# A change to a kernel

A Trainium2 kernel in Tile. Each change is traced through the code before it is run; then its result is given, and at the end why.

## The inputs

From the reference program:

~~~python
D_MODEL = 1024
BATCH = 1
SEQ = 512
DEPTH = 1
CHUNK = 64
Q_BLOCK = 128
N_MEM = 256
EPS = 1e-6
GLA_HEADS = 4
GLA_DK = D_MODEL // 16
GLA_DV = D_MODEL // 8
GLA_LOWRANK = 16
GLA_TAU = 16.0
FOX_HEADS = 8
FOX_DH = D_MODEL // 16
MEM_HEADS = 4
MEM_DH = D_MODEL // 8
D_FF = 4 * D_MODEL
N_BRANCH = 3
GLA_K = GLA_HEADS * GLA_DK
GLA_V = GLA_HEADS * GLA_DV
FOX_W = FOX_HEADS * FOX_DH
MEM_W = MEM_HEADS * MEM_DH
PROJ_SIZES = (GLA_K, GLA_K, GLA_V, GLA_V, GLA_LOWRANK, FOX_W, FOX_W, FOX_W, FOX_HEADS, MEM_W, N_BRANCH * D_MODEL)
D_IN = 2 * GLA_K + 2 * GLA_V + GLA_LOWRANK + 3 * FOX_W + FOX_HEADS + MEM_W + N_BRANCH * D_MODEL
kernel_name = "hybrid_gla_fox_memory_gated_block"
_drawn_inputs = setup_inputs
def setup_inputs(seed: int = 0) -> dict:
    key = jax.random.key(seed)
    ks = jax.random.split(key, 20)
    f32 = jnp.float32
    def nrm(k, shape, fan_in):
        return jax.random.normal(k, shape, f32) * (fan_in ** -0.5)
    def gain(k, shape):
        return 1.0 + 0.02 * jax.random.normal(k, shape, f32)
    L = DEPTH
    return {
        "x": jax.random.normal(ks[0], (BATCH, SEQ, D_MODEL), f32),
        "mem": jax.random.normal(ks[1], (BATCH, N_MEM, D_MODEL), f32),
        "g_mix": gain(ks[2], (L, D_MODEL)),
        "w_in": nrm(ks[3], (L, D_MODEL, D_IN), D_MODEL),
        "w_alpha_up": nrm(ks[4], (L, GLA_LOWRANK, GLA_K), GLA_LOWRANK),
        "b_alpha": 0.02 * jax.random.normal(ks[5], (L, GLA_K), f32),
        "b_forget": jax.random.uniform(ks[6], (L, FOX_HEADS), f32, 1.0, 5.0),
        "g_gla_head": gain(ks[7], (L, GLA_HEADS, GLA_DV)),
        "g_mem": gain(ks[8], (L, D_MODEL)),
        "w_mem_kv": nrm(ks[9], (L, D_MODEL, 2 * MEM_W), D_MODEL),
        "w_gla_o": nrm(ks[10], (L, GLA_V, D_MODEL), GLA_V),
        "w_fox_o": nrm(ks[11], (L, FOX_W, D_MODEL), FOX_W),
        "w_mem_o": nrm(ks[12], (L, MEM_W, D_MODEL), MEM_W),
        "w_out": nrm(ks[13], (L, D_MODEL, D_MODEL), D_MODEL),
        "g_ffn": gain(ks[14], (L, D_MODEL)),
        "w_ff1": nrm(ks[15], (L, D_MODEL, D_FF), D_MODEL),
        "w_ff2": nrm(ks[16], (L, D_FF, D_MODEL), D_FF),
        "g_final": gain(ks[17], (D_MODEL,)),
    }
def setup_inputs(seed=0):
    import zlib
    import numpy as np
    out = dict(_drawn_inputs(seed))
    spreads = {}
    factors = {'g_mix': 3.76,
     'b_alpha': 8.0,
     'g_gla_head': 23.076,
     'g_mem': 8.0,
     'g_ffn': 11.998,
     'g_final': 8.231}
    for name, (base, spread) in spreads.items():
        noise = np.random.default_rng([zlib.crc32(name.encode()), seed]).standard_normal(out[name].shape)
        drawn = base * np.exp(spread * noise) if base else spread * noise
        out[name] = __import__('jax').numpy.asarray(drawn.astype(out[name].dtype))
    for name, factor in factors.items():
        out[name] = (out[name] * factor).astype(out[name].dtype)
    return out
~~~

## The kernel

This version passes the check below. Parts that the changes do not touch are left out, as marked.

~~~python
from contextlib import ExitStack, contextmanager
from functools import partial
from itertools import chain, islice
import concourse.bass as bass
import concourse.tile as tile
from concourse import mybir
from concourse._compat import with_exitstack
F32 = mybir.dt.float32
F32R = mybir.dt.float32r
U8 = mybir.dt.uint8
BF16 = mybir.dt.bfloat16
AF = mybir.ActivationFunctionType
ALU = mybir.AluOpType
AX = mybir.AxisListType
P = 128
D = 1024
S = 512
M = 256
KT = D // P
NT = S // P
# ... lines 21 to 49 left out
def hybrid_block(ctx, tc, chunks, wst, memT, xT, xN, gffn, gfin, wup, cst, out):
    nc = tc.nc
    PSUM = bass.MemoryType.PSUM
    index = {c: i for i, c in enumerate(chunks)}
    uid = [0]
    def nm(s):
        uid[0] += 1
        return f"{s}_{uid[0]}"
    cp = ctx.enter_context(tc.tile_pool(name="const", bufs=1))
    wp = ctx.enter_context(tc.tile_pool(name="weights", bufs=3))
    pmm = ctx.enter_context(tc.tile_pool(name="pmm", bufs=4, space=PSUM))
    pa = ctx.enter_context(tc.tile_pool(name="pa", bufs=4, space=PSUM))
    dram = ctx.enter_context(tc.tile_pool(name="dram", bufs=1, space=bass.MemoryType.DRAM))
    def pool(name, side=None, bufs=1):
        return tc.tile_pool(name=name, bufs=bufs, side=side, reuse_waits="tile")
    def mmt(shape=None):
        return pmm.tile(shape or [P, 512], F32, tag="mm", name=nm("mm"))
    def at_(shape=None):
        return pa.tile(shape or [P, 512], F32, tag="a", name=nm("a"))
    def f(ap):
        return ap.bitcast(F32)
    cst_s = cp.tile([P, 6 * P], F32, name="cst_s")
    ones = cp.tile([P, P], F32, name="ones")
    mhalf = cp.tile([P, 8], F32, name="mhalf")
    cols_s = cp.tile([P, 24], F32, name="cols_s")
    msk_s = cp.tile([P, 2, P], U8, name="msk_s")
    wup_s = cp.tile([P, 264], F32R, name="wup_s")
    ident, tri, mids = (cst_s[:, i * P:(i + 1) * P] for i in range(3))
    cmask = cst_s[:, 5 * P:]
    gmix, ghead = cols_s[:, 0:8], cols_s[:, 16:20]
    def small(pool_, n, tag, name=None, bufs=1):
        return pool_.tile([P, LINE], F32, tag=tag, name=name or nm(tag), bufs=bufs)[:, :n]
    tsum = {(n, q): dram.tile([2 if 0 < q < 4 else 1, P, 1024], F32, name=f"T{n}_{q}") for q in range(5) for n in (1, 2, 3, 4)}
    def sum_ops():
        for n, src, add in ((1, "11", 0), (3, "12", 0), (1, "12", 1), (3, "22", 1), (2, 1, 0), (2, "22", 1), (4, 2, 0), (4, "21", 1)):
            for q in (0, 4, 1, 2, 3):
                i = index["F", q % 4, 0 if q else 1, src] if isinstance(src, str) else None
                yield tsum[n, q], tsum[src, q] if i is None else wst[i:i + (2 if 0 < q < 4 else 1)], add
    sums = [islice(sum_ops(), *x) for x in ((35,), (35, None))]
    late_on, merged, chunk_n, cast_now, low_now, hold = [], [None], [0], [None], [None], [None]
    def next_sum(after):
# ... lines 91 to 97 stand in the diff
                else:
                    d = nc.gpsimd.dma_start(to, src)
            tc.add_manual_dep(d.ins, after.name, mybir.DependencyInfo(mybir.DependencyClass.Sync, mybir.DependencyReason.DATA),
                              reason="pace")
    @contextmanager
    def in_order(*others):
        engines = (mybir.EngineType.DVE, mybir.EngineType.Activation, mybir.EngineType.SP, *others)
        traced = nc.cur_bb.bb.instructions
        last, behind = traced[-1], {}
        yield
        for i in traced[next(k for k in reversed(range(len(traced))) if traced[k] is last) + 1:]:
            if i.engine in engines:
                if i.engine in behind:
                    tc.add_manual_dep(i, behind[i.engine].name, mybir.DependencyInfo(
                        mybir.DependencyClass.NoSync, mybir.DependencyReason.DATA), reason="order")
                behind[i.engine] = i
    def load_w(key, eng=None):
        i = index[key]
        raw = wp.tile([P, 1024], F32, tag="raw", name=nm("raw"))
        (eng or nc.sync).dma_start(raw, wst[i])
        return raw
    def split_w(raw):
        hi = wp.tile([P, 1024], F32R, tag="hi", name=nm("whi"))
        lo = wp.tile([P, 1024], F32R, tag="lo", name=nm("wlo"))
        with tc.issue_after(hold[0]) if hold[0] is not None else ExitStack():
            cast = nc.scalar.copy(hi, raw)
        low_now[0] = nc.vector.tensor_tensor(lo, raw, f(hi), op=ALU.subtract).ins
        cast_now[0] = cast.ins
        next_sum(cast.ins)
        return hi, lo
    def get_w(key):
        return split_w(load_w(key))
    def mm3(ps, lh, ll, rh, rl, start, stop, on=False):
        nc.tensor.matmul(ps, lh, rh, start=start, stop=False, skip_group_check=on)
        nc.tensor.matmul(ps, lh, rl, start=False, stop=False, skip_group_check=on)
        nc.tensor.matmul(ps, ll, rh, start=False, stop=stop, skip_group_check=on)
    def gT(key, rhi, rlo, evac, n=S):
        hi, lo = (t.rearrange("p (k c) -> p k c", k=KT) for t in (get_w(key) if isinstance(key[0], str) else key))
        ps = mmt()
        for k in range(KT):
            mm3(ps[:, :n], hi[:, k, :], lo[:, k, :], rhi[:, k, :], rlo[:, k, :], k == 0, k == KT - 1)
            if k == KT - 1:
                evac(ps)
            yield
    def gN(keys, lhs, nt, mk, evac, tail=1, get=None):
# ... lines 143 to 145 left out
        for js in steps:
            ws = {j: [t.rearrange("p (k c) -> p k c", k=2) for t in (get or get_w)(keys[j])] for j in js}
            for t in range(nt):
                for j in js:
                    for kk in range(2):
                        k = 2 * j + kk
                        a, b = lhs(k, slice(t * P, (t + 1) * P))
                        mm3(pss[t], a, b, ws[j][0][:, kk, :], ws[j][1][:, kk, :], k == 0, k == 2 * n - 1)
                        if k == 2 * n - 1:
                            evac(t, pss[t])
# ... lines 156 to 160 left out
    def weave(steps, units, *gens, shares=None):
# ... lines 162 to 164 left out
        for i, st in enumerate(steps):
            st()
            due = units * sum(shares[:i + 1]) // sum(shares)
            while done < due and next(fill, fill) is not fill:
# ... lines 169 to 172 left out
    def split(hi, lo, src):
        nc.scalar.copy(hi, src)
        return nc.vector.tensor_tensor(lo, src, f(hi), op=ALU.subtract).ins
# ... lines 176 to 192 left out
    uhl = up.tile([P, 2, KT, S], F32R, tag="uhl", name="uhl")
# ... lines 194 to 198 left out
    gkT = [gp.tile([P, S], F32, name=f"gkT{j}") for j in range(2)]
    gqT = [gp.tile([P, S], F32, name=f"gqT{j}") for j in range(2)]
    gv = gp.tile([P, NT, 512], F32, name="gv")
    sg = [gp.tile([P, S], F32, name=f"sg{j}") for j in range(4)]
    ofh = [ofp.tile([P, S], F32R, name=f"ofh{j}") for j in range(4)]
    ofl = [ofp.tile([P, S], F32R, name=f"ofl{j}") for j in range(4)]
# ... lines 205 to 208 left out
    with pool("front") as fp:
# ... lines 210 to 213 left out
        xt = fp.tile([P, KT, S], F32, name="xt")
        pre = {}
        def lead(key, loads=1, parts=1, after=(None, None, None)):
# ... lines 217 to 219 left out
            for i in range(loads):
                sl = slice(i * 1024 // loads, (i + 1) * 1024 // loads)
                with behind(after[0]):
                    d = nc.sync.dma_start(raw[:, sl], wst[index[key]][:, sl]).ins
            for i in range(parts):
                sl = slice(i * 1024 // parts, (i + 1) * 1024 // parts)
                with behind(after[1]):
                    a = nc.scalar.copy(hi[:, sl], raw[:, sl]).ins
                with behind(after[2]):
                    v = nc.vector.tensor_tensor(lo[:, sl], raw[:, sl], f(hi[:, sl]), op=ALU.subtract).ins
                after = yield d, a, v
        def behind(ins):
            return tc.issue_after(ins) if ins is not None else ExitStack()
# ... lines 233 to 241 left out
        def mem_load(eng, j, end=0, after=None):
            n = 2 * M
            at = j and j * P * n + P * 24
            with behind(after):
                return eng.dma_start(mem_s[:, (3 - j) * n:(4 - j) * n + end],
                                     memT[at:at + P * (n + end)].rearrange("(p c) -> p c", p=P)).ins
        mem_load(nc.scalar, 0, 24)
        d = mem_load(nc.scalar, 1)
        with tc.issue_after(d):
            act = nc.scalar.activation(warm, warm, AF.Exp).ins
        vec, load = None, None
        for j in range(4):
            parts = None
            if j > 1:
                load = mem_load(nc.sync, j, after=load)
            for k in (2 * j, 2 * j + 1):
                with behind(act):
                    act = nc.scalar.mul(mxh[:, k, :], memr[:, KT - 1 - k, :], gmem[:, k:k + 1]).ins
                with behind(vec):
                    vec = nc.vector.scalar_tensor_tensor(mxl[:, k, :], memr[:, KT - 1 - k, :], gmem[:, k:k + 1], f(mxh[:, k, :]),
                                                         op0=ALU.mult, op1=ALU.subtract).ins
                if parts is None:
                    parts = lead(chunks[j], 1 if j else 2, 2, (load, act, vec))
                    load, act, vec = next(parts)
                else:
                    _, act, vec = parts.send((None, act, vec))
# ... lines 268 to 272 left out
        next(lead(chunks[4], after=(load, act, vec)))
# ... lines 274 to 276 left out
        def x_square(j):
            sq = fp.tile([P, 2, S], F32, tag="xsq", name=nm("xsq"), bufs=3)
# ... lines 279 to 282 left out
            sqs.append(sq)
# ... lines 284 to 351 left out
        run(islice(mv, 8))
        low = lead_w(chunks[7], vraws[1])
# ... lines 354 to 357 left out
        power = nc.gpsimd.tensor_tensor(rx, ms, mhalf[:, :NT], op=ALU.pow).ins
        tc.add_manual_dep(low().ins, power.name, mybir.DependencyInfo(mybir.DependencyClass.Sync, mybir.DependencyReason.DATA),
                          reason="rest")
        k_copies(range(4))
        run(islice(mv, 2))
# ... lines 363 to 389 left out
        run(islice(mv, 4))
# ... lines 391 to 419 left out
    with pool("fox") as xp:
        gaT = xp.tile([P, S], F32R, tag="oT", name="gaT")
        def ga_evac(ps):
            hold[0] = nc.scalar.activation(gaT, ps, AF.Identity, bias=cols_s[:, 20:21]).ins
            nc.vector.tensor_tensor(gaT[64:96], ps[64:96], f(gaT[64:96]), op=ALU.subtract)
        def proj(c, evac):
            return gT(("T", "w_in", c), uhi, ulo, evac)
# ... lines 427 to 436 left out
        def decay_logs():
# ... lines 438 to 444 left out
            e = nc.scalar.activation(ab, ab, AF.Exp, scale=-1.0).ins
            with tc.issue_after(e):
                for t in range(NT):
                    e = nc.scalar.activation(sg[t][:, :256], sg[t][:, :256], AF.Exp, scale=-1.0).ins
            with tc.issue_after(e):
                e = nc.scalar.activation(ab, ab, AF.Ln, bias=1.0).ins
# ... lines 451 to 481 left out
        def fox_pair(j):
            QK[j] = [xp.tile([P, S], F32R, tag=g, name=nm(g), bufs=2) for g in ("Qh", "Ql", "Kh", "Kl")]
            qh, ql, kh, kl = QK[j]
            def q_evac(ps):
                nc.scalar.mul(qh, ps, 0.125)
                pend.append(lambda: nc.vector.scalar_tensor_tensor(ql, ps, 0.125, f(qh), op0=ALU.mult, op1=ALU.subtract))
            def k_evac(ps):
                nc.scalar.copy(kh, ps)
                pend.append(lambda: nc.vector.tensor_tensor(kl, ps, f(kh), op=ALU.subtract))
# ... lines 491 to 493 left out
        def first_pair():
            evacs = fox_pair(0)
            ws = [[x.rearrange("p (k c) -> p k c", k=KT) for x in pre[chunks[n]]] for n in (8, 9)]
            pss = [mmt() for _ in range(2)]
            for k in range(KT):
                for u in (uhi, ulo):
                    if k == 0:
                        run(islice(mv, 1))
                    for w, ps in zip(ws, pss):
# ... lines 503 to 509 left out
            for w, ps, evac in zip(ws, pss, evacs):
                for k in range(KT):
                    nc.tensor.matmul(ps, w[1][:, k, :], uhi[:, k, :], start=False, stop=k == KT - 1)
                evac(ps)
        pend = []
        def low_parts(after=None):
            with tc.issue_after(after) if after is not None else ExitStack():
                for op in pend:
                    op()
            pend.clear()
        live, rows = {}, {}
# ... lines 521 to 579 left out
        def fox_values(h):
# ... lines 581 to 589 left out
            th = xp.tile([P, S], F32, tag="th", name=nm("th"))
            nc.scalar.copy(th[a], po[b])
            if e == 0:
                live["o"] = xp.tile([P, S], F32, tag="oT", name=nm("oT"))
            oT = live["o"]
            nc.vector.tensor_tensor(oT[a], po[a], th[a], op=ALU.add)
# ... lines 596 to 603 left out
        def v_chunks(c, evac):
            return gN([("N", "w_in", 2 * j, c) for j in range(4)], of(uhi, ulo), NT, mmt, evac)
# ... lines 606 to 609 left out
        run(islice(fv, 16))
        decay_sums()
        run(islice(fv, 4))
# ... lines 613 to 615 left out
        run(islice(fv, 5))
# ... lines 617 to 633 left out
        steps.append((V_, 7, 0))
# ... lines 635 to 639 left out
    mp = mst.enter_context(pool("merge", side="right"))
    acc = [mp.tile([P, D], F32, name=f"acc{t}") for t in range(NT)]
    ogp = mst.enter_context(pool("ogla", side="right"))
    xsp = mst.enter_context(pool("sums", side="right"))
    omst = ExitStack()
    omp = omst.enter_context(pool("omem", side="right"))
    omt = [omp.tile([P, 2, S], F32R, tag=f"om{j}", name=f"om{j}") for j in range(4)]
# ... lines 647 to 649 left out
    def outputs(wo, oh, ol, to):
        for c in range(2):
            ws = [[x.rearrange("p (k c) -> p k c", k=2) for x in get_w(("N", wo, 2 * j, 512 * c))] for j in range(2)]
            for t in range(NT):
                ps = mmt()
                sl = slice(t * P, t * P + P)
                for k in range(4):
                    mm3(ps, oh[k][:, sl], ol[k][:, sl], ws[k // 2][0][:, k % 2, :], ws[k // 2][1][:, k % 2, :], k == 0, k == 3)
                    if k == 3:
                        nc.scalar.copy(half_of(to[t], c), ps)
                    yield
    def gla_g(j, pool_, tag):
        def evac(ps):
            tt = pool_.tile([P, S], F32, tag=tag, name=nm("tt"))
            nc.scalar.activation(tt, ps, AF.Tanh, scale=0.5)
            nc.vector.scalar_tensor_tensor(sg[j], tt, 1.0, ps, op0=ALU.add, op1=ALU.mult)
            nc.vector.tensor_scalar(sg[j], sg[j], ghead[:, j:j + 1], 0.5, op0=ALU.mult, op1=ALU.mult)
        return proj(OFF["gg"] + P * j, evac)
# ... lines 668 to 678 left out
    with pool("mematt") as ap:
        sc = float(P) ** -0.5
        st = {}
        def mem_q(h):
            def evac(ps):
                st["q", h] = [ap.tile([P, S], F32R, tag=g, name=nm(g), bufs=2) for g in ("qh", "ql")]
                split(*st["q", h], ps)
            return proj(OFF["mq"] + P * h, evac)
# ... lines 687 to 709 left out
        def mem_turn(h):
            Pm = st["p", h]
            ph, pl = st["t", h] = [ap.tile([P, 2, S], F32R, tag=g, name=nm(g), bufs=1) for g in ("ph", "pl")]
# ... lines 713 to 728 left out
        weave([partial(fn, i) for fn, i, _ in steps], 48, gla_g(0, mp, "th"), gla_g(1, mp, "th"),
# ... lines 730 to 734 left out
    ogt = [ogp.tile([P, 2, S], F32R, tag=f"og{j}", name=f"og{j}") for j in range(4)]
# ... lines 736 to 740 left out
    with pool("gla") as lp:
# ... lines 742 to 744 left out
        def decays(j):
# ... lines 746 to 759 left out
            kn = lp.tile([P, S], F32, tag="kn", name=nm("kn"))
            kp = lp.tile([P, S], F32, tag="kp", name=nm("kp"))
            kn_ins = nc.vector.tensor_tensor(kn, gkT[j], en, op=ALU.mult).ins
            with tc.issue_after(kn_ins):
                qp, qn = (lp.tile([P, S], F32, tag=g, name=nm(g), bufs=2) for g in ("qpos", "qneg"))
# ... lines 765 to 827 left out
        def gla_turn(h):
# ... lines 829 to 832 left out
            og = lp.tile([P, S], F32, tag="og", name=nm("og"))
# ... lines 834 to 836 left out
        def gate_ready(n):
            ready.append(get_w(gate_key("gate_fox", 1, n)))
        def u_left(n, x):
            to = [omp.tile([P, 1024], F32R, tag=f"om{j}", name=nm("s")) for j in ((0, 1) if n == 1 else (2, 3))]
            lefts[n] = [t.rearrange("p (k t) -> p k t", k=4) for t in to]
# ... lines 842 to 848 left out
            (decays, (0,), 13), (key_turn, (0,), 5), (gla_scores, (0,), 2), (decays, (1,), 9), (key_turn, (1,), 4),
            (gla_values, (0,), 3), (gla_scores, (1,), 5), (gla_turn, (0,), 0), (gla_turn, (1,), 4), (gla_values, (1,), 10),
            (u_lefts, (), 0), (gate_ready, (0,), 0), (gla_turn, (2,), 6), (gate_ready, (1,), 0), (gla_turn, (3,), 0))
        weave([partial(fn, *a) for fn, a, _ in steps], 64, gla_k(1), gla_q(1),
              outputs("w_mem_o", omh, oml, ymem), gla_g(2, lp, "og"), gla_g(3, lp, "og"), shares=[n for *_, n in steps])
    gst.close()
    hp = ctx.enter_context(pool("h"))
    def h_tile(t, name):
        return hp.tile([P, D], F32, tag=f"h{t}", name=nm(name))
    hss = small(hp, 2 * NT, "hss").rearrange("p (t c) -> p t c", c=2)
    def sumsq(sq, src, t, c, n):
        nc.scalar.activation(sq, src[:, 512 * c:512 * c + 512], AF.Square, accum_out=hss[:, t, n:n + 1])
        if n == 0:
            nc.vector.tensor_scalar(hss[:, t, 0:1], hss[:, t, 0:1], 1.0 / D, EPS, op0=ALU.mult, op1=ALU.add)
    def rms_tile(pool_, t):
        ms = pool_.tile([P, 1], F32, tag="ms", name=nm("ms"), bufs=2)
        r = pool_.tile([P, 1], F32, tag="rr", name=nm("rr"), bufs=2)
        nc.vector.tensor_scalar(ms, hss[:, t, 1:2], 1.0 / D, hss[:, t, 0:1], op0=ALU.mult, op1=ALU.add)
        nc.gpsimd.tensor_tensor(r, ms, mhalf[:, :1], op=ALU.pow)
        return r
    late = ExitStack()
    with pool("outp") as op_:
        def own_tile(i, g):
            return op_.tile([P, 1024], F32R, tag=f"f{i}{g}", name=nm(f"f{i}{g}"))
        quad = lambda t: t.rearrange("p (k t) -> p k t", k=4)
        S1, S4 = (lefts[n] for n in (1, 4))
        S2 = [quad(own_tile(1, g)) for g in "hl"]
        S3 = [t[:, 0:4, 256:512] for t in (uhi, ulo)]
        GATE = {1: [t[:, 0:4, 0:256] for t in (uhi, ulo)], 2: [t[:, 4:8, 0:256] for t in (uhi, ulo)],
                4: [t[:, 4:8, 256:512] for t in (uhi, ulo)], 5: S1, 6: S2, 3: S4, 7: S3}
        def left(to, raw):
            nc.scalar.copy(to[0], raw)
            nc.vector.tensor_tensor(to[1], raw, f(to[0]), op=ALU.subtract)
        def vec(to, x, y, op=ALU.add):
            return nc.vector.tensor_tensor(to, x, y, op=op).ins
        GATES = ("gate_fox", "gate_mem", "gate_gla")
        ORDER = (1, 2, 5, 3, 6, 7, 4)
        rounds = [(g, n) for g in range(3) for n in ORDER]
        rounds[-1:] = [("Y", 1), (2, 4), ("Y", 0), ("O", 1), ("O", 0)]
# ... lines 888 to 894 stand in the diff
            g, n = r
            raws[r, c] = load_w({"Y": ("N", "w_gla_o", 2 * c, 512 * n), "O": ("N", "w_out", 4 * n + 2 * c, 0)}[g] if g in ("Y", "O")
                                else gate_key(GATES[g], n, c))
        def load_sum(g, n, other):
            nc.sync.dma_start(sum_tile(g, n, other), wst[index[gate_key(GATES[g], "12" if other else "11", n)]])
        def plus(g, n, other, b):
            nc.gpsimd.dma_start(sum_tile(g, n, other), wst[index[gate_key(GATES[g], b, n)]], accum_op=ALU.add)
        def source(r, c):
            return raws[r, c] if (r, c) in raws else sum_tile(r[0], c, r[1] == 7)
        def pair_tiles():
            split_n[0] += 1
            if split_n[0] % 4:
                return [wp.tile([P, 1024], F32R, tag=x, name=nm(x)) for x in ("hi", "lo")]
            return [own_tile(0, x) for x in "hl"]
        def high(r, c):
            ws[r, c] = pair_tiles()
            next_sum(nc.scalar.copy(ws[r, c][0], source(r, c)).ins)
        def low(r, c):
            hi, lo = ws[r, c]
            nc.vector.tensor_tensor(lo, source(r, c), f(hi), op=ALU.subtract)
            if r[0] not in ("Y", "O") and r[1] in (1, 5, 6) and r != (0, 1):
                plus(r[0], c, 0, {1: "12", 5: "22", 6: "21"}[r[1]])
        def mms(r, t):
            g, n = r
            if g in ("Y", "O"):
                lh, ll = (ogh, ogl) if g == "Y" else ([x[:, 4 * n + k] for k in range(4)] for x in (mh, ml))
                if t == 0 and r != ("O", 0):
                    wide[g, n] = [(at_ if g == "O" or n else mmt)() for _ in range(NT)]
                ps = wide[g, n or int(g == "O")][t]
                start, stop = r != ("O", 0), r != ("O", 1)
            else:
                lh, ll = ([x[:, k] for k in range(4)] for x in GATE[n])
                if t == 0 and n in (1, 2, 5):
                    cur[n] = [(at_ if n == 2 else mmt)() for _ in range(2)]
                ps = cur[{1: 1, 6: 1, 7: 1, 4: 1, 2: 2, 5: 5, 3: 5}[n]][t]
                start, stop = n in (1, 2, 5), True
            for c in range(2):
                wh, wl = (x.rearrange("p (k c) -> p k c", k=2) for x in ws[r, c])
                for k in range(2):
                    kk = 2 * c + k
                    mm3(ps, lh[kk][:, spans[t]], ll[kk][:, spans[t]], wh[:, k, :], wl[:, k, :], start and kk == 0, stop and kk == 3,
                        g not in ("Y", "O"))
        def buffer(m):
            return op_.tile([P, 2, S], F32, tag=f"ct{m}" if m < 2 else "f3h", name=nm("ct"))
# ... lines 939 to 947 stand in the diff
                last_merge(n, t)
            if g == "O" and n == 0:
                res_evac(0)(t, wide["O", 1][t])
            if n == 1 and g in (0, 1, 2):
                if t == 0:
                    th[g, 0, 0] = buffer(0)
                nc.scalar.copy(th[g, 0, 0][:, t], cur[1][t])
            if n == 2:
                vec(th[g, 0, 0][:, t], th[g, 0, 0][:, t], cur[2][t])
                tanh(g, 0, 0, t)
            if n == 5:
                if t == 0:
                    th[g, 1, 1] = buffer(1)
                nc.scalar.copy(th[g, 1, 1][:, t], cur[5][t])
            if n == 6:
                if t == 0:
                    th[g, 0, 1] = buffer(2)
                x = th[g, 0, 1][:, t]
                nc.scalar.copy(x, cur[1][t])
                vec(x, cur[5][t], x, ALU.subtract)
                tanh(g, 0, 1, t)
            if n == 7:
                x = th[g, 1, 1][:, t]
                vec(x, x, cur[1][t], ALU.subtract)
                tanh(g, 1, 1, t)
            if n == 4:
                if t == 0:
                    th[g, 1, 0] = buffer(2)
                nc.scalar.activation(th[g, 1, 0][:, t], cur[1][t], AF.Tanh, scale=0.5)
                if g < 2:
                    todo.append((g, 1, 0, t))
        def merge(g, i, c, half):
            t = 2 * i + half
            x, a = th[g, i, c][:, half], half_of(acc[t], c)
            if g == 0:
# ... lines 983 to 989 stand in the diff
            vec(a, a, x)
        def turn(t, c):
            pt = (at_ if c else mmt)([P, 4, P])
            for k in range(4):
                nc.tensor.transpose(pt[:, k, :], half_of(acc[t], c)[:, k * P:(k + 1) * P], ident)
            h, l = (x[:, 4 * c:4 * c + 4, spans[t]] for x in (mh, ml))
            nc.scalar.mul(h, pt, 0.5)
            nc.vector.scalar_tensor_tensor(l, pt, 0.5, f(h), op0=ALU.mult, op1=ALU.subtract)
        def sum_three():
            x = xsum[2]
            nc.vector.scalar_tensor_tensor(x, x, -1.0, A22[0], op0=ALU.mult, op1=ALU.subtract)
            vec(x, x, A22[1], ALU.subtract)
        def res_evac(c):
            def go(t, ps):
                cs = slice(512 * c, 512 * c + 512)
                added[t] = nc.vector.tensor_tensor(hN[t][:, cs], hN[t][:, cs], ps, op=ALU.add).ins
                sumsq(unp[0].tile([P, 512], F32, tag="hsq", name=nm("hsq"), bufs=2), hN[t], t, c, c)
                if c == 1:
                    r = rms_tile(unp[0], t)
                    un[t] = unp[0].tile([P, D], F32, tag="un", name=nm("un"), bufs=2)
                    for g in range(2):
                        gs_ = slice(512 * g, 512 * g + 512)
                        scaled[t] = nc.vector.scalar_tensor_tensor(un[t][:, gs_], hN[t][:, gs_], r, gf[:, gs_],
                                                                   op0=ALU.mult, op1=ALU.mult).ins
            return go
        unp, un, added, scaled = [], {}, {}, {}
        at_round = {r: i for i, r in enumerate(rounds)}
        loads, early, after = {}, {}, {}
        def at(when, key, fn, *args, shift=0):
            when.setdefault(max(0, at_round[key] + shift), []).append((fn, args))
        for g in range(3):
            for c in range(2):
                at(loads, (g, 1), get, (g, 2), c, shift=-3)
            for c in range(2):
                at(loads, (g, 1), get, (g, 3), c, shift=c)
                at(loads, (g, 5), plus, g, c, 1, "22")
                if g < 2:
                    at(loads, (g, 7), load_sum, g + 1, c, 0)
                    at(loads, (g, 4), load_sum, g + 1, c, 1)
        for r, back in ((("Y", 1), -4), (("Y", 0), -2), (("O", 1), -2), (("O", 0), -2)):
            for c in range(2):
                at(loads, r, get, r, c, shift=back)
        for r, fn, *args in (((0, 5), left, S2, xsum[2]), ((0, 5), sum_three),
                             ((0, 6), left, S3, xsum[2])):
            at(early if r[1] == 6 else after, r, fn, *args)
        def go(when, i):
            for fn, args in when.get(i, []):
                fn(*args)
        ws.update({((0, 1), n): w for n, w in enumerate(ready)})
        split_n[0] = 2
        mh = ml = None
        hN, now = [], [rounds[0]]
        with in_order(mybir.EngineType.Pool):
            for other in range(2):
                for n in range(2):
                    load_sum(0, n, other)
            for n in range(2):
                plus(0, n, 0, "12")
            for i, r in enumerate(rounds):
                now[0] = r
                if r == (2, 7):
                    omst.close()
                    mhp = late.enter_context(pool("mhl"))
                    mh, ml = (mhp.tile([P, KT, S], F32R, name=x) for x in ("mh", "ml"))
                if r == ("Y", 0):
                    hN += [h_tile(t, "h") for t in range(NT)]
                    gf = hp.tile([P, D], F32, tag="gf", name="gf")
                    for t in (2, 3, 0, 1):
                        nc.sync.dma_start(hN[t], xN[t * P:(t + 1) * P, :])
                    nc.sync.dma_start(gf, gffn)
                if r == ("O", 0):
                    mst.close()
                    unp.append(late.enter_context(pool("un")))
# ... lines 1063 to 1088 stand in the diff
        b11, b12 = ([bp.tile([P, 1024], F32, name=f"b{n}{i}") for i in range(2)] for n in ("11", "12"))
        plain = {(0, 0): b11[0], (0, 1): b11[1], (1, 0): b12[0], (1, 1): b12[1]}
        own_n = [0]
        def own_w(key):
            hi, lo = (own_tile(own_n[0] % 4, g) for g in "hl")
            own_n[0] += 1
            split(hi, lo, load_w(key))
            return hi, lo
        def out_w(key):
            return own_w(key) if key[2] < 4 else get_w(key)
        c1 = gN([("N", "w_out", 2 * j, 512) for j in range(4)], of(mh, ml), NT, mmt, res_evac(1), tail=4, get=out_w)
        run(islice(c1, 24))
        with tc.issue_after(cast_now[0]), tc.issue_after(low_now[0]):
            ws = [own_w(("F", 0, 0, b)) for b in ("11", "21")]
        def u2_turn(t):
            for g in range(2):
                pt = at_([P, 4, P])
                for k in range(4):
                    nc.tensor.transpose(pt[:, k, :], un[t][:, (4 * g + k) * P:(4 * g + k + 1) * P], ident)
                sl = slice(t % 2 * P, t % 2 * P + P)
                if g or t < 2:
                    last = split(*(x[:, 2 * g + t // 2, :, sl] for x in u2), pt)
                copy = nc.scalar.copy(plain[t // 2, g].rearrange("p (k t) -> p k t", k=4)[:, :, sl], pt).ins
            return last, copy
        U2 = {1: (u2, 0), 2: (u2, 2), 3: (u2, 1), 4: (u2, 3)}
        def first_mms(n, w, ps, go=None, low_last=False):
            wh, wl = (t.rearrange("p (a k c) -> p a k c", a=2, k=4) for t in w)
            (uh, ul), s = U2[n]
            def mm(a, k, x, y, start, stop):
                nc.tensor.matmul(ps[:, a, :], x[:, a, k, :], y[:, s, k, :], start=start, stop=stop, skip_group_check=go is not None)
            for low in range(1 + low_last):
                for a in range(2):
                    for k in range(4):
                        if not low:
                            mm(a, k, wh, uh, k == 0 if go is None else go and a == k == 0, False)
                            mm(a, k, wh, ul, False, False)
                        if low or not low_last:
                            mm(a, k, wl, uh, False, k == 3 and (go is None or a == 1))
                        yield
        banks = [[mmt([P, 2, 256]) for _ in range(2)] for _ in range(2)]
        u2_turn(0)
        run(islice(c1, 5))
# ... lines 1131 to 1133 left out
        run(first_mms(1, ws[0], banks[0][0], True))
        rest = first_mms(2, ws[1], banks[0][1], True)
        run(islice(rest, 4))
# ... lines 1137 to 1140 left out
    with pool("ff") as yp:
# ... lines 1142 to 1148 left out
        held = {}
        def scratch():
            return yp.tile([P, S], F32, tag="sq", name=nm("sq"), bufs=2)
        def sub(to, x, y, op=ALU.subtract):
            return nc.vector.tensor_tensor(to, x, y, op=op).ins
        def add(to, x, op=ALU.add):
            return nc.vector.tensor_tensor(to, to, x, op=op).ins
        split_now = [None, None]
        def split_b(raw):
            hi, lo = (wp.tile([P, 1024], F32R, tag=g, name=nm(g)) for g in ("hi", "lo"))
            split_now[0] = nc.scalar.copy(hi, raw).ins
            split_now[1] = nc.vector.tensor_tensor(lo, raw, f(hi), op=ALU.subtract).ins
            return hi, lo
        load_n = [0]
        def fetch(src):
            load_n[0] += 1
            raw = (yp if load_n[0] % 4 == 0 else wp).tile([P, 1024], F32, tag="raw", name=nm("raw"))
            nc.sync.dma_start(raw, src)
            return raw
        def ring(src):
            return split_b(fetch(src))
# ... lines 1170 to 1172 left out
        def left(i, slot, src):
            split(ch[i][:, slot, :], cl[i][:, slot, :], src)
# ... lines 1175 to 1187 left out
        def first_quarter():
# ... lines 1189 to 1192 left out
            raws, ws = {}, {}
            def get(n, i):
                raws[n, i] = fetch(block(0, n, i))
            def high(n, i):
                hi, lo = (wp.tile([P, 1024], F32R, tag=g, name=nm(g)) for g in ("hi", "lo"))
                ws[n, i] = hi, lo
                nc.scalar.copy(hi, raws[n, i])
            def low(n, i):
                hi, lo = ws[n, i]
                return nc.vector.tensor_tensor(lo, raws[n, i], f(hi), op=ALU.subtract).ins
            def mms(n, i):
                run(first_mms(n, ws[n, i], banks[i][n in (2, 5, 3)], n in (1, 2, 5), True))
            def part(x, src, lows=False):
                x = [z.rearrange("p k t -> p (k t)") for z in x]
                if not lows:
                    nc.scalar.copy(x[0], src)
                else:
                    nc.vector.tensor_tensor(x[1], src, f(x[0]), op=ALU.subtract)
            sums = [[x[:, n] for x in u2s] for n in range(3)]
            fours = [[x[:, 1, 2 * k:2 * k + 2, :] for x in u2] for k in range(2)]
            def left_high(i, slot, src):
                nc.scalar.copy(ch[i][:, slot, :], src)
            def left_low(i, slot, src):
                nc.vector.tensor_tensor(cl[i][:, slot, :], src, f(ch[i][:, slot, :]), op=ALU.subtract)
            for n, behind in ((1, added[3]), (2, scaled[3])):
                get(n, 1)
                high(n, 1)
# ... lines 1220 to 1225 left out
            with tc.issue_after(norm_end[0]), tc.issue_after(norm_end[1]), in_order():
                nc.scalar.copy(o11[0], flat[0][1])
                sub(b_22, b_21, b_22)
                high(5, 0)
                add(o11[0], flat[0][0])
                part(sums[0], b_22)
                low(5, 0)
                get(6, 0)
                part(sums[0], b_22, True)
# ... lines 1235 to 1238 left out
                high(5, 1)
                nc.scalar.copy(o11[1], flat[1][1])
                left_high(0, 0, o11[0])
                part(sums[1], b_11)
# ... lines 1243 to 1245 left out
                part(sums[1], b_11, True)
                high(6, 0)
# ... lines 1248 to 1251 left out
                high(6, 1)
# ... lines 1253 to 1262 left out
                high(3, 0)
# ... lines 1264 to 1272 left out
                part(sums[2], b_21)
                part(sums[2], b_21, True)
                high(3, 1)
# ... lines 1276 to 1278 left out
                high(7, 0)
# ... lines 1280 to 1290 left out
                high(7, 1)
# ... lines 1292 to 1296 left out
                high(4, 0)
# ... lines 1298 to 1302 left out
                high(4, 1)
# ... lines 1304 to 1310 left out
                def second(n, i, ps):
                    w = [x.rearrange("p (k c) -> p k c", k=2) for x in ws[n, 2 + i]]
# ... lines 1313 to 1318 left out
                for i in range(2):
                    raws[1, 2 + i] = raws[5, 2 + i] = b11[i]
                high(1, 2)
                low(1, 2)
                square(0)
                high(1, 3)
# ... lines 1325 to 1330 left out
                high(2, 2)
# ... lines 1332 to 1336 left out
                high(2, 3)
# ... lines 1338 to 1345 left out
                high(5, 2)
# ... lines 1347 to 1350 left out
                high(5, 3)
# ... lines 1352 to 1359 left out
            def rest():
                for t in range(2):
                    evac(0, 2, t, two[t])
# ... lines 1363 to 1390 left out
        def joint_product(n, w, to):
            wh, wl = (t.rearrange("p (a k c) -> p a k c", a=2, k=4) for t in w)
            u = u2j[:, :, 0] if n == 1 else u2sj[:, :, 0]
            for a in range(2):
# ... lines 1395 to 1398 left out
                x = to[:, 256 * a:256 * a + 256]
# ... lines 1400 to 1412 left out
        def evac(q, n, t, ps):
            if n in (1, 2):
                add(C(0, 0, t), ps)
            if n == 3:
                add(C(0, 1, t), ps)
            if n == 6:
                add(C(0, 1, t), ps, ALU.subtract)
                if q == 0:
                    nc.scalar.copy(R7[t], ps)
                else:
                    add(R7[t], ps)
            if n == 7:
                add(R7[t], ps)
            if n == 4:
                add(C(1, 0, t), ps)
        CHAIN = (3, 6, 7, 4)
        LEFT = {1: 0, 2: 1, 5: 2, 3: 0, 6: 3, 7: 1, 4: 2}
        def load_blocks(q):
            for b, to in (("11", b11), ("12", b12)):
                for i in range(2):
                    last = nc.sync.dma_start(to[i], wst[index["B", q, i, b]]).ins
            return last
        def factor_raw(q, n, i):
            if n in (2, 3):
                return fetch(wst[index["B", q, i, {2: "21", 3: "22"}[n]]])
            to, x = {1: (b11, None), 5: (b11, "12"), 6: (b11, "22"), 7: (b12, "22"), 4: (b11, "21")}[n]
            if x is not None:
                nc.gpsimd.dma_start(to[i], wst[index["B", q, i, x]], accum_op=ALU.add)
            return to[i]
        def second_mms(q, n, js, ps, w, ts=range(2), cols=slice(0, 512), fresh=None):
            keep, on = n in (1, 5), q == NQ - 1 and n in CHAIN
            first, end = fresh or (not (keep and q or on), not keep or q == NQ - 1)
            for t in ts:
# ... lines 1446 to 1450 left out
                if q < NQ - 1 and js[-1] == 1 and not keep and (q or n != 2):
                    evac(q, n, t, ps[t])
# ... lines 1453 to 1470 left out
        def last_product():
            q = NQ - 1
            ws, raws, two = {}, {}, [mmt() for _ in range(2)]
            one, five = held[1], held[5]
            def get(n, i):
                raws[n, i] = factor_raw(q, n, i)
            def high(n, i):
                ws[n, i] = [wp.tile([P, 1024], F32R, tag=g, name=nm(g)) for g in ("hi", "lo")]
                nc.scalar.copy(ws[n, i][0], raws[n, i])
            def low(n, i):
                hi, lo = ws[n, i]
                nc.vector.tensor_tensor(lo, raws[n, i], f(hi), op=ALU.subtract)
            def mms(n, *js, to=None, **kw):
                w = {i: [x.rearrange("p (k c) -> p k c", k=2) for x in ws[n, i]] for i in js}
                second_mms(q, n, js, to or {2: two, 5: five, 3: five}.get(n, one), w, **kw)
            def left_high(i, slot, src):
                nc.scalar.copy(ch[i][:, slot, :], src)
            def left_low(i, slot, src):
                nc.vector.tensor_tensor(cl[i][:, slot, :], src, f(ch[i][:, slot, :]), op=ALU.subtract)
# ... lines 1490 to 1516 left out
            with in_order():
                for i in range(2):
                    high(1, i)
# ... lines 1520 to 1523 left out
                high(2, 0)
# ... lines 1525 to 1530 left out
                high(2, 1)
# ... lines 1532 to 1537 left out
                high(5, 0)
# ... lines 1539 to 1542 left out
                high(5, 1)
# ... lines 1544 to 1551 left out
                high(3, 0)
# ... lines 1553 to 1556 left out
                high(3, 1)
# ... lines 1558 to 1564 left out
                high(6, 0)
# ... lines 1566 to 1570 left out
                high(6, 1)
# ... lines 1572 to 1577 left out
                high(7, 0)
# ... lines 1579 to 1584 left out
                high(7, 1)
# ... lines 1586 to 1591 left out
                high(4, 0)
# ... lines 1593 to 1601 left out
                high(4, 1)
# ... lines 1603 to 1619 left out
                mms(4, 0, 1, ts=[1], to=[None, one[1][:, :256]], cols=slice(0, 256))
# ... lines 1621 to 1626 left out
                mms(4, 0, 1, ts=[1], to=[None, rest], cols=slice(256, 512), fresh=(True, True))
# ... lines 1628 to 1701 left out
    same = (s // 64) == (t // 64)
# ... lines 1703 to 1717 left out
def build(chunks, arrays):
# ... lines 1719 to 1722 left out
    out = nc.dram_tensor("out_0_dram", (S, D), F32, kind="ExternalOutput").ap()
# ... lines 1724 to 1727 left out
def kernel(**inputs):
# ... lines 1729 to 1732 left out
    return r.results[0]["out_0_dram"].reshape(1, S, D)
~~~

## The check

Each version is built for the chip and then run in the instruction-level simulator with its race detector on. The run must end, and the outputs must be finite and agree with the reference within bounds. A version can fail by a data race, a semaphore race, a deadlock, NaN or inf, wrong values, a read of memory that it has not written, or a refusal by the build. The simulator fills memory that was never written with NaN and refuses most reads of bytes that still belong to an earlier tile. Tile gives a tile its slot at its first write; tiles of one tag take their slots in the order in which the code first writes them, while other ready work may be reordered; a deadlock over slots is found when the kernel is built.

## Change 1, to the kernel above

~~~diff
--- before.py
+++ after.py
@@ -91,7 +91,7 @@
         chunk_n[0] += 1
         if chunk_n[0] <= 7:
             return
-        for to, src, add_ in islice(sums[len(late_on)], 1 if late_on or chunk_n[0] <= 14 else 2):
+        for to, src, add_ in islice(sums[len(late_on)], 2 if chunk_n[0] <= 16 else 1):
             with tc.issue_after(merged[0]) if late_on else ExitStack():
                 if add_:
                     d = nc.gpsimd.dma_start(to, src, accum_op=ALU.add, max_dma_last_dim=8192)
@@ -888,7 +888,7 @@
         pair = [[h_tile(2 * m + n, "wb") for n in range(2)] for m in range(2)]
         def sum_tile(g, n, other):
             return pair[(g + other) % 2][n]
-        raws, ws, cur, th, wide, todo = {}, {}, {}, {}, {}, []
+        raws, ws, cur, th, wide, todo, bent = {}, {}, {}, {}, {}, [], []
         spans = [slice(t * P, t * P + P) for t in range(NT)]
         split_n = [0]
         def get(r, c):
@@ -939,9 +939,13 @@
         def tanh(g, i, c, t):
             x = th[g, i, c]
             if t:
+                bent.append((x, (g, i, c)))
+        def bend():
+            for x, to in bent:
                 nc.scalar.activation(x, x, AF.Tanh, scale=0.5)
-                if g < 2:
-                    todo.extend((g, i, c, t) for t in range(2))
+                if to[0] < 2:
+                    todo.extend((*to, t) for t in range(2))
+            bent.clear()
         def evac(r, t):
             g, n = r
             if g == "Y":
@@ -983,7 +987,7 @@
                 nc.vector.scalar_tensor_tensor(a, x, 1.0, a, op0=ALU.add, op1=ALU.mult)
             else:
                 nc.vector.scalar_tensor_tensor(x, x, 1.0, half_of(ymem[t], c), op0=ALU.add, op1=ALU.mult)
-                merged[0] = nc.gpsimd.tensor_tensor(a, a, x, op=ALU.add).ins
+                merged[0] = vec(a, a, x)
         def last_merge(c, t):
             x, a = th[2, t // 2, c][:, t % 2], half_of(acc[t], c)
             nc.vector.scalar_tensor_tensor(x, x, 1.0, wide["Y", c][t], op0=ALU.add, op1=ALU.mult)
@@ -1063,26 +1067,29 @@
                 go(loads, i)
                 go(early, i)
                 n = NT if r[0] in ("Y", "O") else 2
-                parts, due = todo[:2], [(r2, c) for r2 in rounds[i + 1:i + 2] for c in range(2)]
-                del todo[:2]
+                parts, due = todo[:1], [(r2, c) for r2 in rounds[i + 1:i + 2] for c in range(2)]
+                del todo[:1]
+                for x in parts:
+                    merge(*x)
+                if i:
+                    evac(rounds[i - 1], NT - 1 if rounds[i - 1][0] in ("Y", "O") else 1)
                 for t in range(n):
                     mms(r, t)
-                    if t:
+                    if t == 0:
+                        for x in due:
+                            high(*x)
+                            low(*x)
+                        bend()
+                        go(after, i)
+                        if r == (2, 7):
+                            late_on.append(1)
+                    else:
                         evac(r, t - 1)
                     if r == ("Y", 0):
                         turn(t, 1)
                     if r == ("O", 1):
                         turn(t, 0)
-                    if t == 0:
-                        for x in parts:
-                            merge(*x)
-                        for x in due:
-                            high(*x)
-                            low(*x)
-                        go(after, i)
-                        if r == (2, 7):
-                            late_on.append(1)
-                evac(r, n - 1)
+            evac(r, n - 1)
         u2j = up.tile([P, 2, 4, 4, 256], F32R, tag="uhl", name="u2")
         u2 = [u2j[:, i] for i in range(2)]
         bp = ctx.enter_context(pool("blocks", side="right"))
~~~

### Trace

1. The diff, in order.
   - `next_sum`: the pacing count becomes 2 while `chunk_n[0] <= 16`, else 1. It touches the `tsum` DRAM tiles.
   - New list `bent`.
   - `tanh` now only records `(x, key)` when t is 1. `bend()` issues the ACT activation and extends `todo`.
   - `merge`: for g = 1 the final add moves from Pool to DVE, and `merged[0]` is that DVE instruction.
   - Round loop: one merge per round instead of two, placed before the matmuls. The last `evac` of a round moves to the top of the next round. `high`/`low`, `bend` and `after` follow `mms(r, 0)`.
   - Tags involved: `ct0`, `ct1`, `f3h` (pool `outp`, bufs 1), PSUM tags `mm` and `a` (4 each), `hi`/`lo`.

2. `next_sum`. `sums[0]` is `islice(sum_ops(), 35)`, so a faster draw only takes the same ordered operations earlier. Once `late_on` is set, `chunk_n` must be at most 16 for a draw of 2. The printed counts put `split_w` calls well past 16 by then: `outputs` and the gate rounds both draw chunks. The late draw is therefore 1, as before. Each DMA still has its Sync edge to `after`, and tile dependencies order the accumulates. This closes.

3. `merged[0]` on DVE. `tc.issue_after(merged[0])` now yields an edge only for instructions on DVE, while the block traces a Pool DMA. The block gives no ordering there. Data order still comes from the tile accesses, and the Sync edge to `after` remains. The operands of `vec(a, a, x)` are SBUF fp32, legal on DVE. This is a pacing effect only.

4. Does delayed `evac(.., 1)` break PSUM? For n = 1, 6, 7, 4 all parts use `cur[1]`. In round 4 (n = 6), `evac((0,6),1)` is traced at the top of round 5, before `mms((0,7),1)` writes that bank again. The PE write is traced after the reads, so Tile orders it. The same holds for 5 to 3 and for 7 to 4. No read sees a later sum.

5. Closing pools. `evac(("Y",0),3)` is traced in round ("O",1), before `mst.close()` at ("O",0), and it precedes the `turn(t, 0)` calls reading `acc`. `evac(("Y",1),3)` comes before `turn(t, 1)` in ("Y",0). `th[2,1,1]` is bent in round ("Y",1) before `evac(("Y",1),0)`. These close.

6. Round numbers: `ORDER = (1,2,5,3,6,7,4)`, so for g = 0 the rounds are 0..6, for g = 1 they are 7..13, and (2,1) is 14, (2,2) is 15. Does one merge per round keep up with the buffers? Hand run for g = 0:
   - Round 2: `evac((0,2),1)` fills `bent`; `bend` gives `todo` = two halves of (0,0,0).
   - Rounds 3 and 4 merge them. Round 5: nothing to merge; `bend` adds two halves of (0,0,1).
   - Round 6: merge (0,0,1,0); `bend` adds two of (0,1,1). At t = 1, `evac((0,4),0)` calls `buffer(2)`, tag `f3h`, and ACT writes it. Its predecessor in the one slot is `th[0,0,1]`, whose second half is merged only in round 7.

7. Is that first overlap a cycle? The ACT write needs the DVE merge (0,0,1,1) at the top of round 7. DVE work traced before that merge is the round 6 merge, `evac((0,7),1)` and the two `low` calls for (1,1). Those `low` calls need `high` copies that ACT issues at t = 0 of round 6, before the write. DVE therefore reaches the merge, the old tile is released, and ACT proceeds. No cycle here.

8. Continue from `todo` = (0,1,1,0), (0,1,1,1), (0,1,0,0), then (0,1,0,1) appended in round 7.
   - Round 8 merges (0,1,1,0). Round 9 merges (0,1,1,1), before the new `ct1` write; `bend` adds two of (1,0,0).
   - Round 10 merges (0,1,0,0). Round 11 merges (0,1,0,1), before `evac((1,6),0)` writes a new `f3h`.
   - Round 12 merges (1,0,0,0); `bend` adds (1,0,1,0), (1,0,1,1).
   - Round 13 merges (1,0,0,1); `bend` adds two of (1,1,1). `todo` starts with (1,0,1,0), (1,0,1,1).
   - Round 13, t = 1: `evac((1,4),0)` does `th[1,1,0] = buffer(2)` and `nc.scalar.activation(th[g, 1, 0][:, t], ...)`. Call this instruction A. The slot still belongs to `th[1,0,1]`, and both of its merges are ahead: (1,0,1,0) at the top of round 14, (1,0,1,1) at the top of round 15.

9. What stands on DVE between those two merges? In round 14, `due` is (2,2) with c = 0, 1, and at t = 0 the loop runs `high(*x)` then `low(*x)`. `high` is `nc.scalar.copy(ws[r, c][0], ...)` on ACT; `low` is a DVE subtract reading `f(hi)`. `in_order(mybir.EngineType.Pool)` covers DVE, Activation and SP by default, and it chains each instruction to the previous one on its engine in traced order. So:
   - A waits for the release of `th[1,0,1]`, hence for merge (1,0,1,1) on DVE.
   - That merge is behind `low((2,2), c)` on DVE.
   - `low((2,2), c)` needs `high((2,2), c)` on ACT.
   - `high((2,2), c)` is behind A on ACT.
   
   This is a closed cycle.

10. Could another slot break it? `buffer` passes no `bufs`, and `pool("outp")` has bufs 1. `f3h` is shared with `own_tile(3, "h")`, which adds a user and no slot. Could a reorder break it? The order edges chain both engines, so neither `high` nor the merge can move ahead. The slot is taken at A's write, which is exactly the blocked step. The old merge rate of two per round emptied (1,0,1) in round 12, so the old code did not meet this.

11. Weighing. The pacing, PSUM and pool-closing changes close. The `f3h` cycle between rounds 13 and 15 follows from printed lines alone and exists on every schedule. It is one over slots, so it should be found while the kernel is built, before any value is computed. The forecast is a deadlock: the ACT tanh of (1,4) waits for a merge that stands behind work waiting on ACT itself.

Verdict before the run: it deadlocks (chance of passing: 4 in 100).

### Result

The version deadlocked.

~~~text
DeadlockException: Deadlock detected!
Tile raw_571_3607 (needed by I-3608, InstDMACopy from kernel.py::117) is waiting for a slot of tag 'raw' of pool 'weights' (bufs=3); all of that tag's slots are held by raw_547_3444, raw_548_3446, raw_563_3566.
Tile ct_562_3564 (needed by I-3565, InstActivation from kernel.py::980) is waiting for a slot of tag 'f3h' of pool 'outp' (bufs=1); all of that tag's slots are held by ct_553_3481.
If the tiles on a line above must be live at the same time, raise bufs= for their tag or give some of them another tag.
  line 1738, in kernel: nc = build(chunks, arrays)
  line 1731, in build: with tile.TileContext(nc, schedule_with_timeline_sim=True) as tc:
~~~

## Trying a fix

Steps 8 and 9 found it: `ct_562` is `th[1,1,0]`, `ct_553` is `th[1,0,1]`. `raw_571`, round 15's load, waits because round 14's stuck `high` and `low` of (2,2) keep `raw_547` and `raw_548`. Draining two merges per round supplies the release.

~~~diff
--- before.py
+++ after.py
@@ -1068,6 +1068,6 @@
                 go(early, i)
                 n = NT if r[0] in ("Y", "O") else 2
-                parts, due = todo[:1], [(r2, c) for r2 in rounds[i + 1:i + 2] for c in range(2)]
-                del todo[:1]
+                parts, due = todo[:2], [(r2, c) for r2 in rounds[i + 1:i + 2] for c in range(2)]
+                del todo[:2]
                 for x in parts:
                     merge(*x)
~~~

Both merges of (0,0,1) now stand at the top of round 6 and both of (1,0,1) at the top of round 13, each before the `f3h` write of `evac((g, 4), 0)`. The `ct0` and `ct1` holders also end earlier, and no tile is added. The late `evac`, `bend`, DVE merge and new pacing stay. The remaining risk is a hidden fault beyond round 15, in the Y and O rounds or in the `next_sum` transfers. Chance of passing: 80 in 100.

The patched version passed the check.

The run confirms that two merges per round remove the deadlock and that no second fault stood behind it; the patched version was not run on a chip. The patch cures the fault. It gives up the single merge per round and keeps the rest of the change. A tag of its own for the n = 4 result would be another place to mend, at the cost of SBUF space.

## Why change 1 failed

The deciding rule is that a slot passes on only after the last use of the tile that holds it, so that use must not stand behind work that waits on the blocked engine. It comes from Tile's slot rule and the `in_order` chains. Before the change, `todo[:2]` drained both halves of each g < 2 tanh buffer in one round, ahead of the next write to its tag.

On a chip. The build stops while the instructions are being ordered, so no program exists and nothing reaches a chip.

The trace in hindsight. Steps 8 and 9 decided it, and both recount correctly. So does step 7's finding that the g = 0 overlap closes.

Step 2 is false in "a faster draw": from `chunk_n` 17 the draw falls from 2 to 1, so the 35 sums end at call 33, where the earlier code ended at call 28. Its "well past 16" holds on printed lines: `high` calls `next_sum`, and it runs twice in each of the 19 rounds before (2, 7), where `late_on` is set. The step is wrong to count the gate rounds as `split_w` calls: they raise `chunk_n` through `high`.

The patched version keeps the new pacing, the delayed `evac`, `bend` and the DVE add, and it passed, so those doubts are settled for the check. The trace named no second fault, and the run showed none.

To carry over. When a change lowers how many queued consumers run per round, replay the queue for every loop trip against each tag whose slots can all be held at once, a single-slot tag first. Check whether the consumer that frees the slot is chained behind work that needs the engine already waiting for that slot.
